# A change to a kernel

A Trainium2 kernel in Tile. Each change is traced through the code before it is run; then its result is given, and at the end why.

## The inputs

From the reference program:

~~~python
D_MODEL = 1024
BATCH = 1
SEQ = 1024
DEPTH = 1
HEAD_DIM = 64
GRID_W = 64
NA_HEADS = 8
NA_KH_MAX = 8
NA_KW = 16
NA_QCB = NA_KW
NA_SPAN = 2 * NA_KW
SW_HEADS = 8
SW_KV_HEADS = 2
SW_WINDOW = 128
SW_BLOCK = 128
T5_BUCKETS = 32
T5_MAX_DIST = 128
FFN_HIDDEN = -(-8 * D_MODEL // (3 * 256)) * 256
A_W = NA_HEADS * HEAD_DIM
B_QW = SW_HEADS * HEAD_DIM
B_KVW = SW_KV_HEADS * HEAD_DIM
IN_WIDTHS = [A_W, A_W, A_W, B_QW, B_KVW, B_KVW, D_MODEL, D_MODEL]
IN_WIDTH = sum(IN_WIDTHS)
IN_SPLITS = list(np.cumsum(IN_WIDTHS)[:-1])
RMS_EPS = 1e-6
NEG_INF = -1e30
kernel_name = "hybrid_natten_swa_gated_encoder_block"
_drawn_inputs = setup_inputs
def setup_inputs(seed: int = 0) -> dict:
    key = jax.random.key(seed)
    ks = jax.random.split(key, 18)
    f32 = jnp.float32
    def w(k, shape, fan_in):
        return jax.random.normal(k, shape, f32) * fan_in ** -0.5
    def gain(k, shape):
        return 1.0 + 0.05 * jax.random.normal(k, shape, f32)
    return {
        "x": jax.random.normal(ks[0], (BATCH, SEQ, D_MODEL), f32),
        "norm_mix": gain(ks[1], (DEPTH, D_MODEL)),
        "w_in": w(ks[2], (DEPTH, D_MODEL, IN_WIDTH), D_MODEL),
        "q_norm_a": gain(ks[3], (DEPTH, HEAD_DIM)),
        "k_norm_a": gain(ks[4], (DEPTH, HEAD_DIM)),
        "rpb_a": 0.1 * jax.random.normal(ks[5], (DEPTH, 2 * NA_KH_MAX - 1, 2 * NA_KW - 1, NA_HEADS), f32),
        "q_norm_b": gain(ks[6], (DEPTH, HEAD_DIM)),
        "k_norm_b": gain(ks[7], (DEPTH, HEAD_DIM)),
        "sink_b": 1.0 + 0.5 * jax.random.normal(ks[8], (DEPTH, SW_HEADS), f32),
        "t5_table": 0.1 * jax.random.normal(ks[9], (T5_BUCKETS, SW_HEADS), f32),
        "w_branch_a": w(ks[10], (DEPTH, A_W, D_MODEL), A_W),
        "w_branch_b": w(ks[11], (DEPTH, B_QW, D_MODEL), B_QW),
        "w_out": w(ks[12], (DEPTH, D_MODEL, D_MODEL), D_MODEL),
        "norm_ffn": gain(ks[13], (DEPTH, D_MODEL)),
        "w_gate": w(ks[14], (DEPTH, D_MODEL, FFN_HIDDEN), D_MODEL),
        "w_up": w(ks[15], (DEPTH, D_MODEL, FFN_HIDDEN), D_MODEL),
        "w_down": w(ks[16], (DEPTH, FFN_HIDDEN, D_MODEL), FFN_HIDDEN),
    }
def setup_inputs(seed=0):
    import zlib
    import numpy as np
    out = dict(_drawn_inputs(seed))
    spreads = {}
    factors = {'norm_mix': 5.489,
     'q_norm_a': 8.0,
     'k_norm_a': 8.0,
     'rpb_a': 6.878,
     'q_norm_b': 8.0,
     'k_norm_b': 8.0,
     'sink_b': 8.0,
     't5_table': 8.0,
     'norm_ffn': 6.508}
    for name, (base, spread) in spreads.items():
        noise = np.random.default_rng([zlib.crc32(name.encode()), seed]).standard_normal(out[name].shape)
        drawn = base * np.exp(spread * noise) if base else spread * noise
        out[name] = __import__('jax').numpy.asarray(drawn.astype(out[name].dtype))
    for name, factor in factors.items():
        out[name] = (out[name] * factor).astype(out[name].dtype)
    return out
~~~

## The kernel

This version passes the check below. Parts that the changes do not touch are left out, as marked.

~~~python
from contextlib import ExitStack
import numpy as np
import concourse.bass as bass
import concourse.tile as tile
from concourse import mybir
from concourse.masks import make_identity
from concourse._compat import with_exitstack
F32 = mybir.dt.float32
# ... lines 9 to 14 stand in the diff
T = 1024
D = 1024
FFN = 2816
# ... lines 18 to 23 stand in the diff
        return ((128 * idx, 128), (512 + 128 * idx, 128), (1024 + 128 * idx, 128)), 2, 2
    return ((1536 + 256 * idx, 256), (2048 + 64 * idx, 64), (2176 + 64 * idx, 64)), 4, 1
@with_exitstack
def block_kernel(ctx, tc, x, xt, xo, small, w_qkv, w_gates, rpb, t5, w_branch, w_out, w_gate, w_up, w_down,
                 onehot, namask, out):
    nc = tc.nc
    P = 128
    cst = ctx.enter_context(tc.tile_pool(name="cst", bufs=1))
    big = ctx.enter_context(tc.tile_pool(name="big", bufs=1))
    wp = ctx.enter_context(tc.tile_pool(name="wp", bufs=1))
    hx = ctx.enter_context(tc.tile_pool(name="hx", bufs=1))
    psp = ctx.enter_context(tc.tile_pool(name="psp", bufs=1, space=bass.MemoryType.PSUM))
    drp = ctx.enter_context(tc.tile_pool(name="drp", bufs=1, space=bass.MemoryType.DRAM))
# ... lines 37 to 39 left out
    def bank(tag, name):
        return psp.tile([P, 512], F32, tag=tag, name=name, bufs=BANKS[tag])
    def f(ap):
        return ap.bitcast(F32)
    def split(hi, lo, src, eng=None, scale=None):
        if scale is None:
            a = nc.scalar.copy(hi, src)
            b = (eng or nc.vector).tensor_tensor(lo, src, f(hi), ALU.subtract)
        else:
            a = nc.scalar.activation(hi, src, AF.Copy, scale=scale)
            b = nc.vector.scalar_tensor_tensor(lo, src, scale, f(hi), op0=ALU.mult, op1=ALU.subtract)
        return a.ins, b.ins
    NWU = 8
    def w_hi(name):
        return wp.tile([P, 512], F32R, tag="whi", name=name + "h", bufs=NWU)
    def w_lo(name):
        return wp.tile([P, 512], F32R, tag="wlo", name=name + "l", bufs=NWU)
    def w_stage(name):
        return wp.tile([P, 1024], F32, tag="wst", name=name + "s", bufs=2)
    def slot_u(nm, dt=F32):
        return big.tile([P, T], dt, tag="U", name=nm, bufs=8)
    def slot_v(nm, dt=F32):
        return big.tile([P, T], dt, tag="V", name=nm, bufs=8)
    def operand(tag, nm):
        z = big.tile([P, 2, 512], F32R, tag=tag, name=nm, bufs=16 if tag == "H" else 8)
        return z[:, 0, :], z[:, 1, :]
    sum_rows = {}
    def load_pair(j, room, put):
        sum_rows[j] = [room(f"x{z}{j}") for z in "eo"]
        for a, z in enumerate(sum_rows[j]):
            put(z, xt[tok(2 * j + a), :])
    def half_cols(h):
        return slice(h * 512, h * 512 + 512)
    LO, HI = half_cols(0), half_cols(1)
# ... lines 74 to 77 left out
    def temp2(nm):
        return hx.tile([P, 1024], F32, tag="T", name=nm, bufs=2)
    def tok(t):
        return slice(t * P, (t + 1) * P)
    ident = cst.tile([P, P], F32, name="ident")
    make_identity(nc, ident)
    mhalf = cst.tile([P, 16], F32, name="mhalf")
    nc.gpsimd.memset(mhalf, -0.5)
    cols = cst.tile([P, 28], F32, name="cols")
    gmix = cols[:, 0:8]
# ... lines 88 to 90 left out
    gffn = cols[:, 20:28]
    h = [[None, None] for k in range(8)]
    for e, c in ((0, 1), (0, 0), (1, 0), (1, 1)):
        for k in range(e, 8, 2):
            h[k][c] = operand("H", f"h{k}_{c}")
    xts = [[(slot_v if c else slot_u)(f"x{c}_{j}").rearrange("p (k t) -> p k t", k=2) for j in range(4)]
# ... lines 97 to 102 stand in the diff
        if kk is None:
            nc.sync.dma_start(xts[c][j], xo[row:row + P, :].rearrange("p (k t) -> p k t", k=2))
        else:
            row += kk * HD
            nc.sync.dma_start(xts[c][j][:, kk, :], xo[row:row + HD, :].rearrange("r (a t) -> (r a) t", a=2))
    def feature(k, c):
        split(*h[k][c], xts[c][k // 2][:, k % 2, :], scale=gmix[:, k:k + 1])
    rows = {}
    def load_rows(t):
        rows[t] = slot_u(f"rows{t}")
        nc.sync.dma_start(rows[t], x[tok(t), :])
    def row_squares(*which):
        for t in which:
            nc.scalar.activation(rows[t], rows[t], AF.Square, accum_out=rows_rs[:, t:t + 1])
    def row_norm(c):
        d = slice(4 * c, 4 * c + 4)
# ... lines 119 to 124 stand in the diff
    def wide_norm(c, ps):
        spread(ps, rows_rs[:, 4 * c:4 * c + 4])
        nc.scalar.copy(wide_rs[c], ps)
    def load_small():
        nc.scalar.dma_start(cols, small)
# ... lines 130 to 135 stand in the diff
    load_x(0, 0, 0)
    o_dram = drp.tile([16 * P, T], F32, name="o_dram")
    swe = drp.tile([8, 512], F32, name="swe")
    nae = drp.tile([64, 744], F32, name="nae")
    g_dram = drp.tile([32 * P, 512], F32, name="g_dram")
    y_dram = drp.tile([9 * P, 512], F32, name="y_dram")
# ... lines 142 to 144 left out
    vnat = drp.tile([2 * T, HD], F32, name="vnat")
    class GroupWeights:
        def __init__(self, gi, spare=()):
            self.gi, self.spare = gi, spare
            self.st, self.his, self.los = [], [], []
        def load(self, u):
            run(self.loads(u))
        def loads(self, u):
            st = (self.spare[u - 2] if self.spare and u > 1 else w_stage(f"wg{self.gi}_{u}"))[:, :768]
            self.st.append(st.rearrange("p (k c) -> p k c", k=2))
            row = (4 * self.gi + u) * P
            for k in ((0, 1), (1, 2)) if self.gi == 0 and u < 2 else ((0, 2),):
                c = slice(384 * k[0], 384 * k[1])
                nc.sync.dma_start(st[:, c], w_qkv[row:row + P, c])
                yield
        def split(self, k):
            hi, lo = w_hi(f"wg{self.gi}_{k}"), w_lo(f"wg{self.gi}_{k}")
            src = self.st[k // 2][:, k % 2, :]
            if self.gi == 0 and k < 2:
                nc.vector.tensor_copy(hi[:, :384], src)
                nc.vector.tensor_tensor(lo[:, :384], src, f(hi[:, :384]), ALU.subtract)
            else:
                split(hi[:, :384], lo[:, :384], src, nc.gpsimd if k % 2 and self.gi > 1 else nc.vector)
            self.his.append(hi)
# ... lines 169 to 175 left out
    groups = {}
# ... lines 177 to 183 left out
                pending.pop(0)()
    def projection(gi, weights, pending, after=None):
        kind, idx = order[gi]
        ap = att["pool"]
        b = "a" if kind == "na" else "b"
        _, nq, nk = group_columns(kind, idx)
# ... lines 190 to 200 stand in the diff
            if gi:
                for part in parts:
                    att["split"] = part()().ins
            else:
                for low in [part() for part in parts]:
                    low()
        def layout(s0):
            sw = kind == "sw"
            def rev_put(z, own, oth, src, g):
                if sw:
                    def to(z, rows):
                        return z[rows, :].rearrange("p (b r h x) -> p b r h x", b=8, r=2, h=2)[:, :, :, 1 - s0 // 4, :]
                    src = src.rearrange("p (b r x) -> p b r x", b=8, r=2)[:, :, ::-1, ::-1]
                else:
                    def to(z, rows):
                        return z[rows, s0 * P:(s0 + 4) * P].rearrange("p (b x) -> p b x", b=4)
                    src = src.rearrange("p (b x) -> p b x", b=4)[:, :, ::-1]
                hi_of, lo_of = to(z, own), to(z, oth)
                nc.scalar.activation(hi_of, src, AF.Copy, scale=g)
                return lambda: nc.vector.scalar_tensor_tensor(lo_of, src, g, f(hi_of), op0=ALU.mult, op1=ALU.subtract)
            def spot(tp, rows, j):
                return tp[rows, :].rearrange("p (r s c) -> p s r c", s=4, r=16)[:, j] if sw else tp[rows, tok(j)]
            def rows16(z):
                return z.rearrange("p (r x) -> p r x", r=16) if sw else z
            def put(z, rows):
                if not sw:
                    return z[rows, s0 * P:(s0 + 4) * P]
                return z[rows, :].rearrange("p (r h x) -> p r h x", r=16, h=2)[:, :, s0 // 4, :]
            def put_both(z, own, oth, src, g):
                nc.scalar.activation(put(z, own), rows16(src), AF.Copy, scale=g)
                return lambda: nc.vector.scalar_tensor_tensor(put(z, oth), rows16(src), g, f(put(z, own)),
                                                              op0=ALU.mult, op1=ALU.subtract)
            def pair(p_):
                tq = bank("pj" if gi or not s0 else "t", f"tq{gi}_{s0}_{p_}")
                for j in range(4):
                    nc.tensor.transpose(spot(tq, slice(0, P), j), qns[s0 + j][:, tok(p_)], ident)
                both([lambda e=e, own=own, oth=oth: rev_put(q[2 * p_ + e], own, oth, tq[own, :], gq[b][own, :])
                      for e, (own, oth) in enumerate(SIDES)])
            def keys():
                tk = bank("pj" if gi else "o", f"tk{gi}_{s0}")
                for j in range(4):
                    nc.tensor.transpose(spot(tk, slice(0, nk * HD), j), qns[s0 + j][:, nq * HD:nqk], ident)
                both([lambda e=e, own=own, oth=oth: put_both(k1[e], own, oth, tk[own, :], gk[b][own, :])
                      for e, (own, oth) in enumerate(SIDES[:nk])])
                for e, (own, oth) in enumerate(SIDES[:nk]):
                    for c in ([slice(0, T)] if s0 and kind == "sw" else
                              [slice(s0 * P, s0 * P + 512)] if kind == "na" else []):
                        nc.sync.dma_start(f(k2[e][oth, c]), f(k1[e][own, c]))
                        nc.sync.dma_start(f(k2[e][own, c]), f(k1[e][oth, c]))
            def done():
# ... lines 251 to 259 stand in the diff
            lh, ll = (z[:, tok(t % 4)] for z in h[k][t // 4])
            for n in which:
                nc.tensor.matmul(ps[:, :384], (lh, lh, ll)[n], (his, los, his)[n][k][:, :384],
                                 start=(k == 0 and n == 0), stop=(k == 7 and n == 2))
        def squares(tiles):
            n, t0 = len(tiles), tiles[0][0]
            behind = ExitStack()
            if n == 1 and t0 == 4 and kind == "na":
                behind.enter_context(tc.issue_after(att["split"]))
            ss = ap.tile([P, 16], F32, tag="ss", name=f"ss{gi}_{t0}", bufs=4)[:, :n * nh]
            norms = ss.rearrange("p (t h) -> p t h", h=nh)
            for i, (t, ps) in enumerate(tiles):
                qn = ap.tile([P, 320], F32, tag="qn", name=f"qn{gi}_{t}", bufs=7)
                nc.scalar.activation(qn[:, :nqk], ps[:, :nqk], AF.Square)
                nc.vector.tensor_reduce(norms[:, i], qn[:, :nqk].rearrange("p (h e) -> p h e", e=HD),
                                        axis=AX.X, op=ALU.add)
                qns.append(qn)
            if n == 1:
                nc.gpsimd.tensor_scalar(ss, ss, 1.0, rows_eps[:, t0:t0 + 1], op0=ALU.mult, op1=ALU.add)
            else:
                nc.gpsimd.tensor_tensor(norms, norms, rows_eps[:, t0:t0 + n].unsqueeze(2).to_broadcast([P, n, nh]),
                                        ALU.add)
# ... lines 282 to 316 stand in the diff
                nc.vector.tensor_mul(qns[t][:, :nqk].rearrange("p (h e) -> p h e", e=HD),
                                     ps[:, :nqk].rearrange("p (h e) -> p h e", e=HD),
                                     norms[:, i].unsqueeze(2).to_broadcast([P, nh, HD]))
            pending.extend(layout(t - 3) if t % 4 == 3 else [])
        def finish(tiles):
            state = squares(tiles)
            values_out(tiles)
            scalings(*state)
        if gi == 0:
            done = []
            for c in range(2):
                banks = [bank(*z) for z in ((("pj", "pj0_0"), ("pj", "pj0_1"), ("pj", "pj0_2"), ("o", "pj0_3")),
                                            (("s", "pj0_4"), ("s", "pj0_5"), ("t", "pj0_6"), ("t", "pj0_7")))[c]]
                for k in range(8):
                    if not c and k < 4:
                        for part in range(3):
                            for j in range(4):
                                multiply(banks[j], j, k, (part,))
                        for j in range(4):
                            yield 0.489
                        continue
                    for j in range(4):
                        multiply(banks[j], 4 * c + j, k)
                        if c and k in (5, 6) and j == 1:
                            pop(pending)
                        yield 0.489
# ... lines 343 to 349 stand in the diff
                        row_squares(4, 5)
                done += banks
            for k in range(6, 8):
                after.split(k)
            row_squares(6, 7)
            row_norm(1)
            state = squares([(t, done[t]) for t in range(4, 8)])
            values_out(state[0])
            att["scalings"] = lambda: scalings(*state)
            return
# ... lines 360 to 367 stand in the diff
                        scalings(*held)
                        held = ()
                if after and t == 6 and k in (3, 7):
                    after.load(k // 4)
                if after and t == 7 and k:
                    after.split(k - 1)
# ... lines 374 to 376 left out
            if gi == 1 and t < 2:
                held = squares([(t, ps)])
                values_out(held[0])
                if t == 0:
                    att["scalings"]()
                    scalings(*held)
            else:
                finish([(t, ps)])
            if after and t == 7:
                after.split(7)
    def load_units(nm, src, n):
        st = w_stage(nm)
# ... lines 389 to 391 left out
        for u in range(n // 4):
            hi, lo = w_hi(f"{nm}_{u}"), w_lo(f"{nm}_{u}")
# ... lines 394 to 396 left out
    def product(ps, blocks, moving):
        n = len(blocks)
        for k, ((wh, wl), (mh, ml)) in enumerate(zip(blocks, moving)):
            nc.tensor.matmul(ps, wh, mh, start=(k == 0), stop=False)
            nc.tensor.matmul(ps, wh, ml, start=False, stop=False)
            nc.tensor.matmul(ps, wl, mh, start=False, stop=(k == n - 1))
            yield 0.648
    def run(gen):
        for _ in gen:
            pass
    def gate_weights(br, d):
        return load_units(f"wg{br}{d}", w_gates[tok(8 * br + d), :], 8)
    def gate_rows(d, br, half):
        row = (4 * d + 2 * br + half) * P
        return g_dram[row:row + P, :]
    def plain_gate(d, br, wg, step=None, room=()):
        for half in range(2):
            pg = bank("pj", f"pg{d}_{br}_{half}")
            for k, cost in enumerate(product(pg, wg, [h[k][half] for k in range(8)])):
# ... lines 416 to 418 left out
            raw = room[half] if room else wp.tile([P, 512], F32, tag=("whi", "wlo")[half],
                                                  name=f"graw{d}_{br}_{half}", bufs=NWU)
            nc.vector.tensor_mul(raw, pg, wide_rs[half])
            nc.sync.dma_start(gate_rows(d, br, half), raw)
# ... lines 423 to 427 left out
    def filler(pending):
        for gi in range(1, len(order)):
            for i, cost in enumerate(projection(gi, weights[gi], pending, weights.get(gi + 1))):
# ... lines 431 to 434 left out
        for i, (d, br) in enumerate(todo[:3]):
            def step(half, k):
                if i == 0 and not half and k in (1, 4):
                    wide_norm(k // 4, bank("pj", f"wide{k}"))
                if (i, half, k) == (1, 0, 0):
                    load_pair(0, slot_v, dma)
                at_step = 16 * i + 8 * half + k
                if at_step == 32:
                    load_pair(1, slot_v, dma)
                if at_step in range(29, 37) or at_step in range(40, 48):
                    if at_step in (29, 40):
                        j = at_step // 40
                        g22 = early.setdefault("g22", slot_u("g22h") if not j else None)
# ... lines 448 to 459 left out
            yield from plain_gate(d, br, wg, step)
# ... lines 461 to 464 left out
    def row_sums(j, g22):
        (b11, b12), (b21, b22) = (halves(z) for z in sum_rows[j])
        ga, gb = (gmix[:, 2 * j + a:2 * j + a + 1] for a in range(2))
        t1, t2 = halves(temp2(f"ta{j}"))
        t3, t4 = halves(temp2(f"tb{j}"))
        def put(p, t, scale=None):
            mv[p][j] = operand("U" if p in (5, 6) else "V", f"hs{p}_{j}")
            split(*mv[p][j], t, scale=scale)
        nc.vector.tensor_tensor(t1, b12, b11, ALU.subtract)
# ... lines 474 to 476 left out
        nc.scalar.activation(g22, b22, AF.Copy, scale=gb)
        nc.vector.scalar_tensor_tensor(t2, t1, ga, g22, op0=ALU.mult, op1=ALU.subtract)
# ... lines 479 to 481 left out
        nc.vector.scalar_tensor_tensor(t3, b12, ga, g22, op0=ALU.mult, op1=ALU.subtract)
# ... lines 483 to 485 left out
        nc.vector.scalar_tensor_tensor(t4, b21, gb, t2, op0=ALU.mult, op1=ALU.add)
# ... lines 487 to 491 left out
    spare = {0: [slot_u("wst2"), slot_u("wst3")], 1: [slot_v("wst4"), slot_v("wst5")]}
    weights = {gi: GroupWeights(gi, spare.get(gi, ())) for gi in range(len(order))}
    idle = bank("o", "idle")
    def warm_up(n):
        for i in range(n):
            nc.tensor.transpose(idle[:, tok(i % 4)], ident, ident)
    warm_up(15)
    with tc.tile_pool(name="at", bufs=1) as ap:
        att["pool"] = ap
        def window_table():
            oh = ap.tile([P, 512], F32, tag="bias", name="oh", bufs=2)[:40, :]
            ohr = ap.tile([P, 512], F32R, tag="bias", name="ohr", bufs=2)[:40, :]
# ... lines 504 to 506 left out
            nc.vector.tensor_copy(t5s[32:40, :], ident[32:40, 32:40])
# ... lines 508 to 523 left out
                nc.sync.dma_start(nae[8 * h:8 * h + 8, :].rearrange("p (a b) -> p a b", b=24),
                                  bass.AP(src.tensor, src.offset, [[1, 8], [31, 31], [1, 24]]))
        def load_bias(hd):
            kind, h = hd["kind"], hd["h"]
            bt = hd["table"] = ap.tile([P, 768], F32, tag="bias", name=f"b{kind}{h}", bufs=2)
            if kind == "sw":
# ... lines 530 to 536 stand in the diff
        def bias_table(hd):
            bt = hd["table"]
            if hd["kind"] == "sw":
                return lambda qb: bt[:, 128:384] if qb == 0 else (bt[:, 0:256] if qb == 7 else bt[:, 0:384])
            v = hd["raw"].rearrange("p (a d b) -> p d a b", a=16, d=3)
            for o in (0, 384):
                ins = (nc.gpsimd if hd is not heads[0] else nc.vector).tensor_tensor(
                    bt[:, o:o + 384].rearrange("p (d a b) -> p d a b", d=3, a=16), v,
                    bt[:, o:o + 384].rearrange("p (d a b) -> p d a b", d=3, a=16), ALU.add)
                if hd is not heads[0]:
                    tc.keep_in_program_order(ins)
            return lambda qb: bt[:, 512:768] if qb == 0 else (bt[:, 384:640] if qb == 7 else bt[:, 0:384])
        heads = []
        for gi, (kind, idx) in enumerate(order):
            nq, nk = (2, 2) if kind == "na" else (4, 1)
            heads += [dict(gi=gi, kind=kind, hl=hl, kl=hl * nk // nq, h=idx * nq + hl, nq=nq, O={}, E={}, P={})
# ... lines 553 to 559 stand in the diff
            s = bank("s", "s" + nm_)
            qs = q[hd["hl"]][:, tok(qb)]
            ks = slice(b0 * P, b0 * P + n)
            nc.tensor.matmul(s[:, :n], qs, k1[hd["kl"]][:, ks], start=True, stop=False)
            nc.tensor.matmul(s[:, :n], qs, k2[hd["kl"]][:, ks], start=False, stop=True)
            E = ap.tile([P, 386], F32, tag="E", name="E" + nm_, bufs=3)
            nm = ap.tile([P, 2], F32, tag="nm", name="nm" + nm_, bufs=4)
            sw = hd["kind"] == "sw"
            sk = nsink[:, hd["h"]:hd["h"] + 1]
            att["bound"] = nc.vector.tensor_tensor_reduce(E[:, :n], s[:, :n], hd["bias"](qb), -1.0, sk if sw else 1e30,
                                           ALU.add, ALU.min, nm[:, 0:1]).ins
            m = n
            if sw:
                nc.gpsimd.tensor_copy(E[:, n:n + 1], sk)
                m = n + 1
            att["high"] = nc.scalar.activation(E[:, :m], E[:, :m], AF.Exp, bias=nm[:, 0:1], scale=-1.0,
# ... lines 576 to 585 stand in the diff
            nc.sync.dma_start(turned.rearrange("p (r c) -> p r c", c=P), parts.rearrange("p r a c -> p (r a c)"), transpose=True)
        def store_half(hd, half):
            if not half:
# ... lines 589 to 604 stand in the diff
                a, z = max(q0, half * 4), min(q1, half * 4 + 3)
                first = half not in hd["O"]
# ... lines 607 to 621 stand in the diff
        fill_it = filler(pending)
        done_chunks = [0.0, 0]
        def fill(target):
            done_chunks[0] = max(done_chunks[0], target)
            while done_chunks[1] < done_chunks[0]:
                if next(fill_it, None) is None:
                    done_chunks[1] = 1 << 30
                done_chunks[1] += 1
        steps = [(hd, qb) for hd in heads for qb in range(8)]
        n = len(steps)
        blocks = [(hd, kb) for hd in heads for kb in range(8)]
# ... lines 633 to 673 left out
        for i, _ in enumerate(projection(0, weights[0], pending, weights[1])):
# ... lines 675 to 679 left out
        for gi, (kind, _) in enumerate(order):
            due.append(64 * gi + (26 if gi == 0 else 18 if kind == "sw" else 12))
# ... lines 682 to 685 left out
        for g in range(n + LP):
            before = plan[g - 1] if g else due[0]
            if g < n:
                hd, qb = steps[g]
                while hd["gi"] not in ready:
# ... lines 691 to 693 left out
                scores(hd, qb)
# ... lines 695 to 708 left out
    hp = ctx.enter_context(tc.tile_pool(name="hp", bufs=1, reuse_waits="tile"))
    def scratch(nm):
        return hp.tile([P, 512], F32, tag="S", name=nm, bufs=2)
    def weight_sum(nm):
        return hp.tile([P, 512], F32, tag="ws", name=nm, bufs=6)
    def scratch2(nm):
        return hp.tile([P, 1024], F32, tag="e4", name=nm, bufs=4)
    def w_stage2(nm):
        return hp.tile([P, 1024], F32, tag="wf", name=nm, bufs=2)
# ... lines 718 to 720 left out
    def in_turn(*gens):
        gens = list(gens)
        while gens:
            gens = [g for g in gens if next(g, gens) is not gens]
    def bank_sets():
        return [{b: bank(t, f"bank{b}{i}") for b, t in zip("XYVZ", tags)}
                for i, tags in enumerate((("s", "pj", "s", "pj"), ("t", "pj", "t", "o")))]
    chain = [att["high"], att["low"]]
    def in_chain(hi, lo, src, sums=lambda: None):
        with ExitStack() as line:
            for ins in chain:
                line.enter_context(tc.issue_after(ins))
            sums()
            chain[:] = split(hi, lo, src)
    class Seven:
        turn = 0
        def __init__(self, nm, a, n, mv, sets, early=False):
            self.nm, self.n, self.mv, self.early = nm, n, mv, early
# ... lines 739 to 741 left out
            s = [None] + [weight_sum(f"s{i}{nm}")[:, :n * P].rearrange("p (j c) -> p j c", c=P) for i in range(1, 5)]
            self.sums = {1: (s[1], a21, a22, ALU.add), 2: (s[2], a11, s[1], ALU.subtract),
                         3: (s[3], a21, a11, ALU.subtract), 4: (s[4], a12, s[2], ALU.add)}
            self.src = {1: a11, 2: a12, 3: s[4], 4: a22, 5: s[1], 6: s[2], 7: s[3]}
            self.parts = {}
        def add_up(self, *which):
            for i in which:
                if i in self.sums:
                    nc.vector.tensor_tensor(*self.sums.pop(i))
        def prepare(self, p):
            if p not in self.parts:
                hi, lo = self.parts[p] = w_hi(f"{self.nm}_{p}"), w_lo(f"{self.nm}_{p}")
                in_chain(*(z[:, :self.n * P].rearrange("p (j c) -> p j c", c=P) for z in (hi, lo)), self.src[p],
                         lambda: self.add_up(*{5: (1,), 6: (1, 2), 7: (3,), 3: (1, 2, 4)}.get(p, ())))
            return self.parts[p]
        def step(self, p, rows=None):
            hi, lo = self.prepare(p)
            z = {1: "X", 2: "X", 5: "V", 6: "Z" if self.early else "Y", 3: "Y"}.get(p, "Z")
            ps = self.banks[z]
            for j in range(self.n) if rows is None else rows:
                bh, bl = self.mv[p][j]
                first, end = j == 0 and (p in (1, 5) or self.early and p == 3), j == self.n - 1
                nc.tensor.matmul(ps, hi[:, tok(j)], bh, start=first, stop=False, skip_group_check=True)
                nc.tensor.matmul(ps, hi[:, tok(j)], bl, start=False, stop=False, skip_group_check=True)
                nc.tensor.matmul(ps, lo[:, tok(j)], bh, start=False, stop=end, skip_group_check=True)
            if p == 1 or p == 6 and not self.early:
                self.copied = nc.scalar.copy(self.banks["Z" if self.early or p == 6 else "Y"], ps).ins
    class TokenSums(dict):
        def __init__(self, nm, b11, b12, b22, ga=None, gb=None, then=lambda t: None):
            t1, self.t2 = halves(temp2(f"ta{nm}"))
            t3, self.t4 = halves(temp2(f"tb{nm}"))
            self.gb, t2 = gb, self.t2
            self.update({1: (b11, ga), 5: (t1, ga), 6: (t2, None), 7: (t3, None)})
            nc.vector.tensor_tensor(t1, b12, b11, ALU.subtract)
            if ga is None:
                self[3] = (b22, None)
                nc.vector.tensor_tensor(t2, t1, b22, ALU.subtract)
                nc.vector.tensor_tensor(t3, b12, b22, ALU.subtract)
            else:
                g22 = scratch(f"g22{nm}")
                self[3] = (g22, None)
                nc.scalar.activation(g22, b22, AF.Copy, scale=gb)
                nc.vector.scalar_tensor_tensor(t2, t1, ga, g22, op0=ALU.mult, op1=ALU.subtract)
                then(self)
                nc.vector.scalar_tensor_tensor(t3, b12, ga, g22, op0=ALU.mult, op1=ALU.subtract)
        def rest(self, b21):
# ... lines 788 to 790 left out
            else:
                nc.vector.scalar_tensor_tensor(self.t4, b21, self.gb, self.t2, op0=ALU.mult, op1=ALU.add)
            return self
    def gate_loads(d):
        st = [w_stage(f"ga{d}"), w_stage2(f"gb{d}")]
        for br in range(2):
            (nc.sync.dma_start if d < 4 else dma)(st[br], w_gates[tok(8 * br + d), :])
        return Seven(f"g{d}", [two(z) for z in st], 4, mv, sets, early=d < 4)
    def gate_pair(d, order, then={}):
        s = pairs[d]
        ga, gb, p5 = scratch2(f"go{d}_0"), scratch2(f"go{d}_1"), temp2(f"gp{d}")
        x, y, v, z = (s.banks[b] for b in "XYVZ")
        def out(br, half, dst, src):
            nc.vector.tensor_mul(dst, src, wide_rs[half])
            dma(gate_rows(d, br, half), dst)
# ... lines 806 to 809 left out
        for p in order:
# ... lines 811 to 815 left out
            elif p == 5:
                nc.scalar.copy(p5[:, LO], v)
# ... lines 818 to 840 left out
    run(plain_gate(1, 0, last_gate[0], room=halves(slot_u("graw"))))
# ... lines 842 to 848 left out
    def load_o(r0, half):
        for r in range(r0, r0 + 4):
            o_rows[r, half] = hi, lo = operand("H", f"o{r}_{half}")
            for part, z in enumerate((hi, lo)):
                dma(f(z), o_dram[tok(8 * part + r), half_cols(half)])
    def split_o(r0, half):
        for r in range(r0, r0 + 4):
            hi, lo = o_rows[r, half]
            both = scratch(f"os{r}_{half}")
# ... lines 858 to 866 left out
    def load_branch(d):
        st = w_stage(f"wb{d}")
        for br in (1, 0):
            dma(st[:, half_cols(br)], w_branch[tok(d), half_cols(br)])
        for br in (1, 0):
            hi, lo = w_hi(f"wb{br}{d}"), w_lo(f"wb{br}{d}")
            in_chain(hi, lo, st[:, half_cols(br)])
            wb[d, br] = [(hi[:, tok(k)], lo[:, tok(k)]) for k in range(4)]
    def load_sg(d, half):
        for br in (1, 0):
            z = sgs[d, half, br] = weight_sum(f"sg{d}_{half}_{br}")
            dma(z, gate_rows(d, br, half))
# ... lines 879 to 907 left out
    for n, (d, half) in enumerate(turns):
        j, c = d // 2, half_cols(half)
# ... lines 910 to 913 left out
        for br in (1, 0):
            sg = sgs[d, half, br]
            with tc.issue_after(last_copy):
                nc.scalar.activation(sg, sg, AF.Sigmoid)
        for br in (1, 0):
            pb = bank(RING[(2 * n + 1 - br) % 8], f"pb{d}_{br}_{half}")
            sg = sgs[d, half, br]
            run(product(pb, wb[d, br], [o_rows[4 * br + r, half] for r in range(4)]))
            if br:
# ... lines 923 to 926 left out
        if half == 0:
            p = 2 if d % 2 else 1
            my[p][j] = operand("U" if p == 1 else "V", f"y{p}_{j}")
# ... lines 930 to 932 left out
            elif d == 7:
                my[7], my[3] = ([operand("H", f"y{p}_{i}") for i in range(4)] for p in (7, 3))
                for m, q in enumerate((7, 3)):
# ... lines 936 to 940 left out
        elif d % 2:
            (b11, b12), (b21, b22) = halves(y[d - 1]), halves(y[d])
            t = TokenSums(f"y{j}", b11, b12, b22).rest(b21)
            for p in (5, 6):
                my[p][j] = operand("U" if p == 5 else "V", f"y{p}_{j}")
                split(*my[p][j], t[p][0])
            for m, p in enumerate((7, 3, 4)):
# ... lines 948 to 962 left out
    def prefetch_ffn(i):
        if i >= NF:
            return prefetch_down(i - NF)
        st = [w_stage(f"wg{i}_"), w_stage2(f"wu{i}_")]
# ... lines 967 to 983 left out
    def out_row(i, a):
        r[i, a] = scratch2(f"r{i}_{a}")
# ... lines 986 to 991 left out
    BACK = (5, 6, 7, 3, 2, 4)
    def kept(n, j):
        return j == 3 or j == 2 and n < 3
    def fetch(*what):
        for n, j in what:
            mx.setdefault(BACK[n], {})[j] = operand("UUVVHH"[n], f"f{BACK[n]}_{j}")
# ... lines 998 to 1000 left out
    def feed(*what):
        for n, j in what:
            hi, lo = mx[BACK[n]][j]
            src, scale = raw_t[j][BACK[n]]
            split(hi, lo, src if kept(n, j) else f(lo), scale=scale)
# ... lines 1006 to 1011 left out
    def out_pair(i, order, then={}):
# ... lines 1013 to 1017 left out
        def done(a, half, bank_):
# ... lines 1019 to 1021 left out
        def squares(a, half):
            c = half_cols(half)
            if i or (a, half) not in ((0, 0), (1, 1)):
                sq = scratch(f"sq{i}_{a}_{half}")
                nc.scalar.activation(sq, ra[a][:, c], AF.Square)
                return lambda: nc.vector.tensor_add(both_sums[half], both_sums[half], sq)
            nc.scalar.activation(both_sums[half], ra[a][:, c], AF.Square)
            return lambda: None
# ... lines 1030 to 1102 left out
    def ffn_norm(half, ss):
        for j in range(4):
            nc.tensor.transpose(ss[:, tok(j)], both_sums[half][:, tok(j)], ident)
        rs = hp.tile([P, 4], F32, tag="rs", name=f"rs{half}", bufs=2)
# ... lines 1107 to 1117 left out
    us = {}
# ... lines 1119 to 1123 left out
        for _ in range(3):
# ... lines 1125 to 1148 left out
    def first_products(a, b):
        a11, a12, a21, a22 = (z.src[1][:, 2 * m:2 * m + 2] for z in (a, b) for m in range(2))
        sums = [weight_sum(f"sq{z}{a.nm}").rearrange("p (u j c) -> p u j c", u=2, c=P) for z in range(2)]
        s1, s2, s3, s4 = (z[:, u] for z in sums for u in range(2))
        def parts(z, src, cols=512, then=lambda: None):
# ... lines 1154 to 1200 left out
        us[i] = scratch2(f"u{i}")
# ... lines 1202 to 1248 left out
    rs = [ffn_norm(half, sets[half]["V"]) for half in range(2)]
# ... lines 1250 to 1254 left out
    for half in range(2):
# ... lines 1256 to 1260 left out
    for _ in hidden(2):
# ... lines 1262 to 1267 left out
    for i in range(4, NF, 2):
        first = first_products(hid[i], hid[i + 1])
# ... lines 1270 to 1304 left out
def _shape_constants():
# ... lines 1306 to 1317 left out
    tiles = []
# ... lines 1319 to 1324 left out
    return onehot, np.ascontiguousarray(np.concatenate(tiles, axis=1)[::-1])
_INS = ["x", "xt", "xo", "small", "w_qkv", "w_gates", "rpb_a", "t5_table", "w_branch", "w_out",
        "w_gate", "w_up", "w_down"]
def _small(inputs):
    parts = [np.asarray(inputs["norm_mix"])[0].reshape(8, 128).T]
    for name in ("q_norm_a", "k_norm_a", "q_norm_b", "k_norm_b"):
        parts.append(np.tile(np.asarray(inputs[name])[0], 2)[:, None])
    parts.append(np.broadcast_to(np.asarray(inputs["sink_b"]), (128, 8)))
    parts.append(np.asarray(inputs["norm_ffn"])[0].reshape(8, 128).T)
    return np.concatenate(parts, axis=1)
def _blocks(w, width=128):
    rows, cols = w.shape
    w = w.reshape(rows // 128, 128, cols // width, width).transpose(2, 1, 0, 3)
    return w.reshape(-1, rows // 128 * width)
def _weights(inputs):
    w = {name: np.asarray(inputs[name])[0] for name in
         ("w_in", "w_branch_a", "w_branch_b", "w_out", "w_gate", "w_up", "w_down")}
    groups = [np.concatenate([w["w_in"][:, off:off + n] for off, n in group_columns(*z)[0]], axis=1) for z in order]
# ... lines 1343 to 1354 left out
def kernel(**inputs):
# ... lines 1356 to 1359 left out
    def add(name, a):
        a = np.ascontiguousarray(a)
        arrays[f"in_{name}_dram"] = a
        args.append(nc.dram_tensor(f"in_{name}_dram", a.shape, mybir.dt.from_np(a.dtype), kind="ExternalInput").ap())
# ... lines 1364 to 1380 left out
    args.append(nc.dram_tensor("out_0_dram", (D, T), F32, kind="ExternalOutput").ap())
# ... lines 1382 to 1386 left out
~~~

## The check

Each version is built for the chip and then run in the instruction-level simulator with its race detector on. The run must end, and the outputs must be finite and agree with the reference within bounds. A version can fail by a data race, a semaphore race, a deadlock, NaN or inf, wrong values, a read of memory that it has not written, or a refusal by the build. The simulator fills memory that was never written with NaN and refuses most reads of bytes that still belong to an earlier tile. Tile gives a tile its slot at its first write; tiles of one tag take their slots in the order in which the code first writes them, while other ready work may be reordered; a deadlock over slots is found when the kernel is built.

## Change 1, to the kernel above

~~~diff
--- before.py
+++ after.py
@@ -9,6 +9,7 @@
 F32R = mybir.dt.float32r
 F16 = mybir.dt.float16
 BF16 = mybir.dt.bfloat16
+I32 = mybir.dt.int32
 AF = mybir.ActivationFunctionType
 ALU = mybir.AluOpType
 AX = mybir.AxisListType
@@ -18,6 +19,7 @@
 HD = 64
 NEG = -1e30
 EPS = 1e-6
+VS = 2.0 ** -54
 order = [("na", 0), ("sw", 0), ("na", 1), ("sw", 1), ("na", 2), ("na", 3)]
 def group_columns(kind, idx):
     if kind == "na":
@@ -97,6 +99,8 @@
            for c in range(2)]
     rows_rs = cst.tile([P, 8], F32, name="rows_rs")
     rows_eps = cst.tile([P, 8], F32, name="rows_eps")
+    rows_vs = cst.tile([P, 8], F32, name="rows_vs")
+    ones = cst.tile([P, 1], BF16, name="ones")
     wide_rs = [cst.tile([P, 512], F32, name=f"wide_rs{c}") for c in range(2)]
     def load_x(c, j, kk=None):
         row = (4 * c + j) * P
@@ -119,6 +123,7 @@
         nc.gpsimd.tensor_scalar(rows_rs[:, d], rows_rs[:, d], 1.0 / D, EPS, op0=ALU.mult, op1=ALU.add)
         nc.gpsimd.tensor_scalar(rows_eps[:, d], rows_rs[:, d], HD * EPS, 1.0, op0=ALU.mult, op1=ALU.mult)
         nc.gpsimd.tensor_tensor(rows_rs[:, d], rows_rs[:, d], mhalf[:, 0:4], ALU.pow)
+        nc.gpsimd.tensor_scalar(rows_vs[:, d], rows_rs[:, d], VS, 1.0, op0=ALU.mult, op1=ALU.mult)
     def spread(ps, rs):
         for j in range(4):
             nc.tensor.transpose(ps[:, tok(j)], rs[:, j:j + 1].to_broadcast([P, P]), ident)
@@ -130,6 +135,7 @@
         nc.vector.tensor_scalar_mul(nsink, nsink, -1.0)
         for b in "ab":
             nc.vector.tensor_scalar_mul(gk[b], gk[b], HD ** 0.5)
+    nc.gpsimd.memset(ones, 1.0)
     warm = cst.tile([P, 1], F32, name="warm")
     nc.scalar.activation(warm, mhalf[:, 0:1], AF.Exp)
     load_small()
@@ -190,11 +196,17 @@
         nh, nqk = nq + nk, (nq + nk) * HD
         his, los = weights.his, weights.los
         q = [slot_u(f"q{gi}_{j}", F32R) for j in range(nq)]
-        v = [(slot_u if kind == "na" else slot_v)(f"v{gi}_{j}").bitcast(BF16)[:, :8 * 3 * HD].rearrange(
-            "p (t a e) -> p t a e", a=3, e=HD) for j in range(nk)]
+        nv = nk * HD
+        room = (slot_u if kind == "na" else slot_v)(f"v{gi}")
+        v = room.bitcast(F16)[:, :16 * nv].rearrange("p (t j a e) -> p t j a e", j=nk, a=2, e=HD)
+        spare = slot_u(f"sq{gi}") if kind == "na" else room[:, 512:]
+        sq = spare[:, :4 * nv].bitcast(BF16).rearrange("p (k c) -> p k c", c=nv)
+        twice = spare[:, 4 * nv:6 * nv].rearrange("p (j a e) -> p j a e", j=nk, a=2)
+        wide = spare[:, 6 * nv:7 * nv].rearrange("p (j e) -> p j e", e=HD)
+        out_scale = ap.tile([P, 2], F32, tag="us", name=f"us{gi}", bufs=3)
         k1 = [slot_v(f"k1{gi}_{j}", F32R) for j in range(nk)]
         k2 = [slot_v(f"k2{gi}_{j}", F32R) for j in range(nk)]
-        groups[gi] = (q, k1, k2, v)
+        groups[gi] = (q, k1, k2, v, out_scale)
         qns, late_v = [], []
         SIDES = [(slice(e * HD, e * HD + HD), slice(HD - e * HD, 2 * HD - e * HD)) for e in range(2)]
         def both(parts):
@@ -251,9 +263,9 @@
                 if s0 == 4:
                     if late_v:
                         rest = late_v.pop()
-                        nc.scalar.copy(v[0][:, :, 0, :], rest)
-                        nc.vector.tensor_tensor(rest, rest, v[0][:, :, 0, :], ALU.subtract)
-                        thirds(v[0], slice(0, 8), rest)
+                        nc.vector.tensor_tensor(rest, rest, wide.to_broadcast([P, 8, HD]), ALU.mult)
+                        nc.scalar.copy(v[:, :, 0, 0], rest)
+                        nc.vector.tensor_tensor(v[:, :, 0, 1], rest, v[:, :, 0, 0], ALU.subtract)
                     ready.add(gi)
             return [keys] + [lambda p_=p_: pair(p_) for p_ in range(nq // 2)] + [done]
         def multiply(ps, t, k, which=range(3)):
@@ -282,35 +294,43 @@
             nc.gpsimd.tensor_tensor(ss, ss, mhalf[:, :n * nh], ALU.pow)
             behind.close()
             return tiles, norms
-        def thirds(z, t, rest):
-            nc.gpsimd.tensor_copy(z[:, t, 1, :], rest)
-            nc.gpsimd.tensor_tensor(z[:, t, 2, :], rest, z[:, t, 1, :], ALU.subtract)
+        def column_squares(*which):
+            for k in which:
+                nc.scalar.activation(sq[:, k], f(his[k][:, nqk:384]), AF.Square, scale=gmix[:, k:k + 1])
+        def column_norms(ps):
+            for k in range(8):
+                nc.tensor.matmul(ps[:, 384:384 + nv], ones.to_broadcast([P, P]), sq[:, k],
+                                 start=k == 0, stop=k == 7, skip_group_check=True)
+            sums = ps[:, 384:384 + nv].rearrange("p (j e) -> p j e", e=HD).unsqueeze(2).to_broadcast([P, nk, 2, HD])
+            nc.vector.tensor_scalar(twice, sums, 1e-36, 1.0, op0=ALU.max, op1=ALU.mult)
+            bits = twice.bitcast(I32)
+            nc.vector.tensor_scalar(bits, bits, 1, 0x7F800000, op0=ALU.logical_shift_right, op1=ALU.bitwise_and)
+            nc.vector.reciprocal(wide, twice[:, :, 0])
+        def column_scales(ps):
+            for j in range(nk):
+                rows = twice[:, j].rearrange("p a e -> p (a e)")
+                nc.tensor.transpose(ps[:, 384:512], rows, ident)
+                nc.vector.tensor_scalar_mul(out_scale[:, j:j + 1], ps[:, 384:385], 2.0 ** -15 / VS)
         def values_out(tiles):
             behind = ExitStack()
             if len(tiles) == 1 and tiles[0][0] == 4 and kind == "na":
                 behind.enter_context(tc.issue_after(att["split"]))
             for t, ps in tiles:
-                rs = rows_rs[:, t:t + 1]
+                vs = ap.tile([P, 2 * HD], F32, tag="vs", name=f"vs{gi}_{t}", bufs=2)[:, :nv]
                 if kind == "na":
-                    for j in range(nk):
-                        nc.scalar.activation(v[j][:, t, 0, :], ps[:, nqk + j * HD:nqk + j * HD + HD], AF.Copy, scale=rs)
+                    vs = vs.rearrange("p (j e) -> p j e", e=HD)
+                    nc.vector.tensor_tensor(vs, ps[:, nqk:384].rearrange("p (j e) -> p j e", e=HD), wide, ALU.mult)
+                    nc.scalar.activation(v[:, t, :, 0], vs, AF.Copy, scale=rows_vs[:, t:t + 1])
+                    nc.vector.scalar_tensor_tensor(v[:, t, :, 1], vs, rows_vs[:, t:t + 1], v[:, t, :, 0],
+                                                   op0=ALU.mult, op1=ALU.subtract)
                 else:
-                    vs = ap.tile([P, 2 * HD], F32, tag="vs", name=f"vs{gi}_{t}", bufs=2)[:, :HD]
-                    nc.scalar.activation(vs, ps[:, nqk:384], AF.Copy, scale=rs)
+                    nc.scalar.activation(vs, ps[:, nqk:384], AF.Copy, scale=rows_vs[:, t:t + 1])
                     dst = vnat[idx * T + t * 8:idx * T + t * 8 + 1, :]
                     nc.sync.dma_start(bass.AP(dst.tensor, dst.offset, [[64 * HD, 16], [HD, 8], [1, HD]]), vs)
                     if t == 7:
                         vr = slot_v(f"vr{gi}")[:, :512].rearrange("p (b e) -> p b e", e=HD)
                         nc.sync.dma_start(vr, vnat[idx * T:(idx + 1) * T, :].rearrange("(b p) e -> p b e", p=P))
                         late_v.append(vr)
-            for t, ps in tiles if kind == "na" else ():
-                rest = ap.tile([P, 2 * HD], F32, tag="vs", name=f"vr{gi}_{t}", bufs=2)
-                for j in range(nk):
-                    part = rest[:, j * HD:j * HD + HD]
-                    nc.vector.scalar_tensor_tensor(part, ps[:, nqk + j * HD:nqk + j * HD + HD],
-                                                   rows_rs[:, t:t + 1], v[j][:, t, 0, :],
-                                                   op0=ALU.mult, op1=ALU.subtract)
-                    thirds(v[j], t, part)
             behind.close()
         def scalings(tiles, norms):
             for i, (t, ps) in enumerate(tiles):
@@ -343,7 +363,14 @@
                     if c and k == 2:
                         row_squares(0, 1, 2, 3)
                         row_norm(0)
-                        finish(list(enumerate(done)))
+                        state = squares(list(enumerate(done)))
+                        scalings(*state)
+                    if c and k == 4:
+                        column_norms(done[0])
+                        column_scales(done[1])
+                        values_out(state[0])
+                    if c and k in (3, 4):
+                        column_squares(*range(4 * k - 12, 4 * k - 8))
                     for u in {4: (0, 1, 2, 3), 5: (4,), 7: (5,)}.get(k, ()) if c else ():
                         after.split(u)
                     if c and k == 6:
@@ -360,8 +387,14 @@
         held = ()
         for t in range(8):
             ps = bank("pj", f"pj{gi}_{t}")
+            if not t:
+                column_squares(*range(8))
             for k in range(8):
                 multiply(ps, t, k)
+                if not t and k == 7:
+                    column_norms(ps)
+                if t == 1 and k == 5:
+                    column_scales(ps)
                 if (t, k) in ((2, 3), (2, 6)) if gi == 1 and t < 4 else (t % 4, k) in ((0, 6), (1, 3), (2, 2)):
                     pop(pending)
                     if held and k == 6:
@@ -530,7 +563,7 @@
                 src = swe[h:h + 1, 0:384]
                 nc.sync.dma_start(bt[:, :384], bass.AP(src.tensor, src.offset, [[1, P], [1, 384]]))
                 return
-            hd["raw"] = ap.tile([P, 384], F32, tag="braw", name=f"br{kind}{h}", bufs=1)
+            hd["raw"] = temp2(f"br{kind}{h}")[:, :384]
             src = nae[8 * h:8 * h + 1, 0:384]
             nc.sync.dma_start(hd["raw"], bass.AP(src.tensor, src.offset, [[24, 16], [744, 8], [1, 384]]))
             nc.sync.dma_start(bt, namask)
@@ -553,7 +586,7 @@
                       for hl in range(nq)]
         flipped = ap.tile([P, 22 * 2 * P], F16, name="flipped")
         def scores(hd, qb):
-            q, k1, k2, v = groups[hd["gi"]]
+            q, k1, k2 = groups[hd["gi"]][:3]
             nm_ = f"{hd['gi']}_{hd['hl']}_{qb}"
             b0, b1 = max(0, qb - 1), min(7, qb + 1)
             n = (b1 - b0 + 1) * P
@@ -576,10 +609,10 @@
                                                accum_out=nm[:, 1:2]).ins
             nc.vector.reciprocal(nm[:, 1:2], nm[:, 1:2])
             nc.gpsimd.tensor_scalar(nm[:, 1:2], nm[:, 1:2], 32768.0, 1.0, op0=ALU.mult, op1=ALU.mult)
-            F = ap.tile([P, 3, 2, P], F16, tag="F", name="F" + nm_, bufs=3)
+            F = ap.tile([P, 3, 2, P], F16, tag="F", name="F" + nm_, bufs=4)
             parts = F[:, b0 - qb + 1:b1 - qb + 2]
             blocks_of = E[:, :n].rearrange("p (r c) -> p r c", c=P)
-            nc.gpsimd.tensor_scalar(parts[:, :, 0], blocks_of, nm[:, 1:2], 1.0, op0=ALU.mult, op1=ALU.mult)
+            nc.scalar.activation(parts[:, :, 0], blocks_of, AF.Copy, scale=nm[:, 1:2])
             att["low"] = nc.vector.scalar_tensor_tensor(parts[:, :, 1], blocks_of, nm[:, 1:2], parts[:, :, 0],
                                                         op0=ALU.mult, op1=ALU.subtract).ins
             turned = flipped[:, (2 * qb + b0) * 256:(2 * qb + b1 + 1) * 256]
@@ -589,16 +622,16 @@
                 hd["of"] = ap.tile([P, T], F32, tag="of", name=f"of{hd['gi']}_{hd['hl']}", bufs=1)
             of, O = hd["of"], hd["O"][half]
             if hd["kind"] == "na":
-                nc.scalar.activation(of[:, half_cols(half)], O, AF.Copy, scale=1 / 32768)
+                nc.scalar.activation(of[:, half_cols(half)], O, AF.Copy, scale=groups[hd["gi"]][4][:, hd["kl"]:hd["kl"] + 1])
             else:
                 nc.scalar.activation(of.rearrange("p (s r c) -> p r s c", r=16, s=8)[:, 8 * half:8 * half + 8],
-                                     O.rearrange("p (r s c) -> p r s c", r=8, s=8), AF.Copy, scale=1 / 32768)
+                                     O.rearrange("p (r s c) -> p r s c", r=8, s=8), AF.Copy, scale=groups[hd["gi"]][4][:, hd["kl"]:hd["kl"] + 1])
             if half:
                 row = ((0 if hd["kind"] == "na" else 8) + hd["h"]) * HD
                 for part in range(2):
                     nc.sync.dma_start(o_dram[part * D + row:part * D + row + HD, :], of[part * HD:part * HD + HD, :])
         def values(hd, block):
-            v = groups[hd["gi"]][3][hd["kl"]]
+            v = groups[hd["gi"]][3]
             for half, kb in {0: (), 1: ((0, 0), (0, 1)), 5: ((1, 3), (1, 4), (1, 5))}.get(
                     block, ((block // 5, block),)):
                 q0, q1 = max(0, kb - 1), min(7, kb + 1)
@@ -607,15 +640,14 @@
                 if first:
                     hd["O"][half] = bank("o", f"o{hd['gi']}_{hd['hl']}_{half}")
                 last = kb == (4, 7)[half]
-                for i, (piece, plane) in enumerate(((slice(0, 2), 0), (slice(0, 2), 1), (slice(2, 3), 0))):
-                    lhs = v[:, kb, piece].rearrange("p a e -> p (a e)")
-                    rows = lhs.shape[1]
+                lhs = v[:, kb, hd["kl"]].rearrange("p a e -> p (a e)")
+                for plane in range(2):
                     at = [(2 * qq + kb) * 256 + plane * P for qq in range(a, z + 1)]
                     moving = flipped[:, at[0]:at[-1] + P]
                     moving = bass.AP(moving.tensor, moving.offset + P - 1,
                                      [list(moving.ap[0]), [512, z + 1 - a], [-1, P]])
-                    nc.tensor.matmul(hd["O"][half][:rows, (a - half * 4) * P:(z + 1 - half * 4) * P], lhs, moving,
-                                     start=first and i == 0, stop=last and i == 2,
+                    nc.tensor.matmul(hd["O"][half][:, (a - half * 4) * P:(z + 1 - half * 4) * P], lhs, moving,
+                                     start=first and not plane, stop=last and plane == 1,
                                      skip_group_check=True)
                 if last:
                     store_half(hd, half)
~~~

### Trace

1. Hunks in diff order.
 - `I32`, and `VS = 2.0 ** -54`: names only.
 - `rows_vs` [P,8] and `ones` [P,1] BF16 in `cst`; `row_norm` fills `rows_vs`; a memset fills `ones`.
 - `projection`: `v` becomes one F16 slot; `sq`, `twice`, `wide` are views of a U slot (na) or of the upper half of the V slot (sw); `out_scale` under new tag "us", bufs 3.
 - `done`: late sw values scaled by `wide`, then split in two.
 - `thirds` removed; `column_squares`, `column_norms`, `column_scales` added; `values_out` rewritten.
 - Group 0 loop: `finish` split over k = 2 and k = 4, plus squares at k = 3 and 4.
 - Other groups: squares at t = 0, norms after (0,7), scales after (1,5).
 - `hd["raw"]` moves from tag "braw" to tag "T".
 - `F` goes to bufs 4; the plane 0 product moves from GpSimd to ScalarE.
 - `store_half` scales by `out_scale`; `values` makes two matmuls per block instead of three.

2. Shapes of the views. For na, nk = 2 and nv = 128: `v` takes 16·128 = 2048 F16, which is all 1024 words. `sq` takes words 0..511, or 1024 BF16 = 8·128; `twice` takes 512..767 = 2·2·64; `wide` takes 768..895 = 2·64. For sw, nv = 64: `v` fills words 0..511, and from word 512 `sq` takes 256, `twice` 128 and `wide` 64. No view overlaps another or leaves its slot. This closes.

3. Does the scaling stay inside F16? A column sum near 30 has exponent field 131. Shifted right by one and masked with 0x7F800000, the field is 65, so `twice` = 2^-62 and `wide` = 2^62. With `VS` the factor on a value is 2^8. The fields 130 and 131 cover column norms from 2.83 to 5.66. A normalized row of 1024 entries has length at most 32, so the product is at most about 32·5.66·256 = 46,341, below 65,504. `out_scale` = 2^-62·2^-15·2^54 = 2^-23, which undoes 2^15 from the probabilities and 2^8 from the values. The arithmetic is right.

4. Operand legality. `twice` and `bits` are in SBUF. VectorE reads the sums in PSUM as its one PSUM input. GpSimd receives only `rows_rs` and `rows_vs`, both in SBUF. The Trainium skill's page on VectorE scalar operands and raw-bit mode says immediates are raw patterns in bit-vector mode, and both ops of the integer instruction are bitwise. The moving matrix `sq` and stationary `ones` are both BF16; `v` and `flipped` are both F16.

5. Space. `braw` gave 384·4 = 1536 bytes and the fourth `F` takes 3·2·128·2 = 1536. The remaining growth is small: "us", `rows_vs`, `ones`. The total cannot be formed from the printed lines.

6. U slots. An na group held q×2 and v×2; it now holds q×2, v and sq. The count is four either way. `sq` is finished after the last `values_out`, earlier than v. Group 2 starts with two tiles of group 0 and four q of group 1, so its `sq` can take a free slot. No new cycle shows.

7. Group 0, by hand. For c = 0 the four banks are filled and `done` becomes those banks. For c = 1:
 - k = 2: `state = squares(...)`, then `scalings(*state)`.
 - k = 3: the `k == 4` test is false; then `if c and k in (3, 4):` runs `column_squares(*range(0, 4))`, writing `sq[:, 0]` to `sq[:, 3]`. This is the first write of `spare`, so the tile `sq0` gets its slot here.
 - k = 4: the first test in code order is `if c and k == 4:`, which calls `column_norms(done[0])`. Only after it does `if c and k in (3, 4):` call `column_squares(*range(4, 8))`.

8. What does `column_norms` read at k = 4? Its loop is `for k in range(8):` with moving operand `sq[:, k]`. For k = 0..3 the planes were written one trip earlier. For k = 4..7 the planes, words 256..511 of the slot, have had no write under the name `sq0`. Could another call have written them? `column_squares` is called in group 0 only at this place; the call `column_squares(*range(8))` is in the path of groups 1 to 5, since group 0 ends with `return`. Could Tile move the later writes ahead? It tracks dependences from the order traced, so the write of plane 4 that follows the read becomes a write after read and waits for the matmul. Nothing supplies the bytes.

9. Whose bytes are they? Tag U has 8 slots. By c = 1, k = 3 the tiles for `xts[0]` (four), `rows` 0 to 3 and `wst2`, `wst3` have been written: ten, more than eight. So the slot very probably held one of those, and words 256..511 still belong to that earlier tile; were the slot fresh, they would be unwritten. The simulator refuses the first kind.

10. Remaining places. In groups 1 to 5, `if t == 1 and k == 5:` runs `column_scales(ps)` while the sum of `ps[:, :384]` still has k = 6 and 7 to come. The Trainium skill's page on PSUM says `first_mm` clears the bits of the whole 2 KiB bank on the quadrants written. If the transpose carries that flag, as repeated transposes into reused banks suggest, the next multiply overwrites the sum of k = 0..5. On a chip that would give wrong values in tile t = 1, but only after group 0. In group 0, `column_norms(done[0])` and `column_scales(done[1])` go into closed groups, whose data stay.

11. `hd["raw"]` in tag "T" shares two slots with `ta`/`tb`; the raw table is freed after `bias_table`. The DMA that loads it is the writer before that read. No fault is visible.

12. Weighing. The read of `sq[:, 4]` to `sq[:, 7]` in group 0 precedes its writes in the code itself, so it happens on every schedule and comes before any group with the open-sum transpose. The forecast is a refused read of bytes this tile has not written, with wrong values in later groups ranked second.

Verdict before the run: it reads memory that it has not written, or goes out of bounds (chance of passing: 3 in 100).

### Result

The version read memory that it had not written, or went out of bounds.

~~~text
RuntimeError: Attempt to read data for sbuf tensor sq0_284 (id: 83) accessed memory that's potentially conflicting with
  - rows0_231 (line 62, id: 68)
~~~

## Trying a fix

Steps 7 to 9 found this: `sq0_284` is group 0's `spare`, and the bytes `column_norms(done[0])` reads before `column_squares(4..7)` still belong to `rows0_231`. The squares must precede the norms. Step 10's transpose into an open sum likewise comes before its bank is ready and moves too.

~~~diff
--- before.py
+++ after.py
@@ -366,10 +366,10 @@
                         state = squares(list(enumerate(done)))
                         scalings(*state)
+                    if c and k in (3, 4):
+                        column_squares(*range(4 * k - 12, 4 * k - 8))
                     if c and k == 4:
                         column_norms(done[0])
                         column_scales(done[1])
                         values_out(state[0])
-                    if c and k in (3, 4):
-                        column_squares(*range(4 * k - 12, 4 * k - 8))
                     for u in {4: (0, 1, 2, 3), 5: (4,), 7: (5,)}.get(k, ()) if c else ():
                         after.split(u)
@@ -394,5 +394,5 @@
                 if not t and k == 7:
                     column_norms(ps)
-                if t == 1 and k == 5:
+                if t == 1 and k == 7:
                     column_scales(ps)
                 if (t, k) in ((2, 3), (2, 6)) if gi == 1 and t < 4 else (t % 4, k) in ((0, 6), (1, 3), (2, 2)):
~~~

All eight planes of `sq` are now written before group 0's norms, and the order of first writes in tag U stays the same, as does the space. `column_scales` in groups 1 to 5 now follows the closing multiply of tile 1, before its bank is evacuated and long before `store_half` needs `out_scale`. What remains is a fault that the stopped run hid, in the integer instruction, the F16 range or the shared tag T. A pass is likely. Chance of passing: 84 in 100.

The patched version passed the check.

The run confirms the order of squares and norms: the refused read is gone and the outputs agree. The patched version was not run on a chip. The patch cures the fault by order alone. The last squares and the norms shared the trip k = 4 before the patch and still do; only their order in it is turned. Writing all eight planes at k = 3 would also meet the rule, but was not run. The move from `k == 5` to `k == 7` was not tested alone.

## Why change 1 failed

The deciding rule comes from the check: the simulator refuses most reads of bytes that still belong to an earlier tile. Tile's dependences follow program order, so a write placed after a read can only wait for it. Before the change there was no `sq`: `v` was filled by `values_out` and `done`, and `values` read it later.

A chip would read wrong bytes too (not run). After `row_squares`, `rows0` holds FP32 squares of x; read as BF16 they enter the sums behind `wide` and `out_scale`. The power-of-two scaling cancels only while F16 keeps its range, which garbage sums do not ensure.

The trace in hindsight. The forecast was right. Step 8 decided it, and the message settles step 9's either-or: an earlier tile's bytes, not a fresh slot. Step 9's count of ten rests on left-out load calls. Step 4 is false in "GpSimd receives only `rows_rs` and `rows_vs`": the change also adds `nc.gpsimd.memset(ones, 1.0)`; that tile is in SBUF as well. The second fault of step 10, a transpose into the open sum's bank at `t == 1 and k == 5`, rests on an unprinted transpose flag and no run shows it. The patched version does not have it: `t == 1 and k == 7` comes after the last multiply of that tile.

To carry over. When a change spreads the producers of a buffer over loop trips, list which planes are written before the consumer's trip, and within that trip compare the textual order of the consumer's `if` with the producer's.
